# A change to a kernel

A Trainium2 kernel in Tile. Each change is traced through the code before it is run; then its result is given, and at the end why.

## The inputs

From the reference program:

~~~python
D_MODEL = 1024
BATCH = 1
SEQ = 256
DEPTH = 1
DEC_BATCH = 8
DEC_SEQ = 8
PAST_LEN = 1024
PAGE_SIZE = 128
MIX_WIDTH = D_MODEL
ATT_HEADS = 8
HEAD_DIM = 64
ATT_WIDTH = ATT_HEADS * HEAD_DIM
BLOCK = 256
TOPK = 3
QUERY_ROWS = 128
ROPE_THETA = 10000.0
SSM_HEADS = 8
SSM_HEAD_DIM = 64
SSM_INNER = SSM_HEADS * SSM_HEAD_DIM
SSM_GROUPS = 2
SSM_STATE = 128
CONV_W = 4
CONV_DIM = SSM_INNER + 2 * SSM_GROUPS * SSM_STATE
SSD_CHUNK = 128
IN_COLS = 3 * ATT_WIDTH + SSM_INNER + CONV_DIM + SSM_HEADS
MEM_LEN = 256
X_HEADS = 4
X_HEAD_DIM = 128
X_WIDTH = X_HEADS * X_HEAD_DIM
D_FF = 4 * D_MODEL
EPS = 1e-6
kernel_name = 'moba_ssd_parallel_hybrid_step'
~~~

The reference program's inputs, by name, type and shape:

~~~text
x_prompt: float32 [1, 256, 1024]
x_sample: float32 [8, 8, 1024]
mem_prompt: float32 [1, 256, 1024]
cache_k: float32 [1, 80, 128, 8, 64]
cache_v: float32 [1, 80, 128, 8, 64]
page_table: int32 [8, 8]
state_conv: float32 [1, 8, 3, 1024]
state_ssm: float32 [1, 8, 8, 64, 128]
cache_mem_k: float32 [1, 8, 256, 4, 128]
cache_mem_v: float32 [1, 8, 256, 4, 128]
ln_mix_g: float32 [1, 1024]
w_in: float32 [1, 1024, 3080]
q_norm_g: float32 [1, 64]
k_norm_g: float32 [1, 64]
conv_w: float32 [1, 4, 1024]
conv_b: float32 [1, 1024]
dt_bias: float32 [1, 8]
a_log: float32 [1, 8]
d_skip: float32 [1, 8]
ssm_norm_g: float32 [1, 512]
w_out: float32 [1, 1024, 1024]
ln_x_g: float32 [1, 1024]
ln_mem_g: float32 [1, 1024]
wq_x: float32 [1, 1024, 512]
wk_x: float32 [1, 1024, 512]
wv_x: float32 [1, 1024, 512]
qx_norm_g: float32 [1, 128]
kx_norm_g: float32 [1, 128]
wo_x: float32 [1, 512, 1024]
ln_mlp_g: float32 [1, 1024]
w_up: float32 [1, 1024, 4096]
w_down: float32 [1, 4096, 1024]
~~~

## The kernel

This version passes the check below. Parts that the changes do not touch are left out, as marked.

~~~python
from contextlib import ExitStack
import numpy as np
import concourse.bacc as bacc
import concourse.bass as bass
import concourse.tile as tile
from concourse import mybir
from concourse.bass_utils import run_bass_kernel_spmd
F32 = mybir.dt.float32
F32R = mybir.dt.float32r
I32 = mybir.dt.int32
AF = mybir.ActivationFunctionType
ALU = mybir.AluOpType
AX = mybir.AxisListType
P = 128
TP = 256
NB = 8
TS = 8
T = TP + NB * TS
NPAGE = 8
EPS = 1e-6
NEG = -1.0e30
MAGIC = float(0x5F3759DF)
CH = {}
# ... lines 24 to 28 left out
NCHUNK = _at
CST = {}
# ... lines 31 to 35 left out
NCST = _at
PRM = {}
# ... lines 38 to 41 left out
    PRM[_n] = (_at, _at + _c)
    _at += _c
NPRM = _at
NTMP = 12
NKV = 6
AHEAD = 2000
AHEAD2 = 400
def _constants():
    c = np.zeros((P, NCST), np.float32)
    i = np.arange(P)
    def put(name, a):
        lo, hi = CST[name]
        c[:, lo:hi] = a
# ... lines 55 to 59 left out
    bq, tq = (i % 32) // 16, i % 8
# ... lines 61 to 67 left out
    same = s[:, None] // TS == s[None, :] // TS
# ... lines 69 to 87 left out
    r = np.concatenate([np.tile(cos, (4, 1)), np.concatenate([-sin, sin, -sin, sin])], axis=1)
    return c, r.astype(np.float32)
def _rows(w):
    k, m = w.shape
    return w.reshape(k // P, P, m // P, P).transpose(2, 1, 0, 3)
def _layout(a):
# ... lines 94 to 118 left out
    def put(name, v):
        lo, hi = PRM[name]
        p[:, lo:hi] = v
    def cols(v):
        return v.reshape(-1, P).T
# ... lines 124 to 131 left out
    for n, s in (("qg", f["q_norm_g"][0]), ("kg", f["k_norm_g"][0])):
        put(n, np.tile(s, 2)[:, None])
        put(n + "s", np.tile(np.concatenate([s[32:], s[:32]]), 2)[:, None])
# ... lines 135 to 142 left out
_OUT = {"yT": (P, 8, T), "kT": (P, 4, T), "v": (T, 512), "conv": (P, 8, 27), "ssm_p": (P, 512),
        "ssm_s": (NB, P, 512), "mkT": (P, 4, 256), "mvo": (256, 512)}
def _body(tc, nc, I, O):
    V, A, G, S, PE = nc.vector, nc.scalar, nc.gpsimd, nc.sync, nc.tensor
    ctx = ExitStack()
    def pool(name, st=ctx, **kw):
        return st.enter_context(tc.tile_pool(name=name, bufs=1, **kw))
    uid = [0]
    def tl(pl, shape, tag, dt=F32, bufs=1):
        uid[0] += 1
        return pl.tile(shape, dt, tag=tag, name=f"{tag}_{uid[0]}", bufs=bufs)
    cp = pool("cst")
    wp = pool("wgt")
    bg = pool("big")
    tp_ = pool("tmp")
    psp = pool("ps", space=bass.MemoryType.PSUM)
    p1s = ExitStack()
    p1 = pool("p1", st=p1s, side="right")
    stA = ExitStack()
    sa = pool("sa", st=stA)
    def mm():
        return tl(psp, [P, 512], "mm", bufs=3)
    def ms():
        return tl(psp, [P, 512], "ms", bufs=3)
    def sc():
        return tl(psp, [P, 1024], "sc", bufs=1)
    def tm(n=512, dt=F32):
        return tl(tp_, [P, n], "t", dt, bufs=NTMP)
    def bigr():
        return tl(bg, [P, 8, T], "big", F32R, bufs=4)
    def bigf(shape=(P, 8, T)):
        return tl(bg, list(shape), "big", bufs=4)
    def kv(shape, dt=F32):
        return tl(p1, list(shape), "kv", dt, bufs=NKV)
    def pt_(shape):
        return tl(p1, list(shape), "p", bufs=4)
    def by_seq(ap):
        return ap.rearrange("p (b t) -> p b t", t=TS)
    def by_head(ap):
        return ap.rearrange("p (h q) -> p h q", q=64)
    prm = tl(cp, [P, NPRM], "prm")
    cst = tl(cp, [P, NCST], "cst")
    pt = tl(cp, [1, NB * NPAGE], "pt", I32)
    xT = bigf()
    raws = {}
    def load(i, ahead=True):
        with ExitStack() as st:
            if ahead:
                st.enter_context(tc.high_priority(offset=AHEAD))
            raws[i] = tl(wp, [P, 1024], "wr", bufs=4)
            S.dma_start(raws[i], I["w"][i])
    S.dma_start(prm, I["prm"])
    S.dma_start(xT[:, 0:2, :], I["xT"][:, 0:2, :])
    load(CH["q"], False)
    for h in range(1, 4):
        S.dma_start(xT[:, 2 * h:2 * h + 2, :], I["xT"][:, 2 * h:2 * h + 2, :])
    load(CH["q"] + 1, False)
    S.dma_start(cst, I["cst"])
    rc, rn = tm(264), tm(264)
# ... lines 202 to 204 left out
    def C(name):
        lo, hi = CST[name]
        return cst[:, lo:hi]
    def R(name):
        lo, hi = PRM[name]
        return prm[:, lo:hi]
    ident = C("ident")
    def transpose(out, in_):
        n = in_.shape[0]
        PE.transpose(out, in_, ident[:n, :n])
    def chunk(i):
        if i not in raws:
            load(i)
        raw = raws.pop(i)
        with tc.high_priority(offset=AHEAD2):
            hi = tl(wp, [P, 1024], "wh", F32R, bufs=3)
            A.activation(hi, raw, AF.Copy)
            lo = tl(wp, [P, 1024], "wl", F32R, bufs=3)
            V.tensor_tensor(lo, raw, hi, op=ALU.subtract)
        return hi, lo
    def gemm3(out, w, cols, xh, xl, start, stop):
        hi, lo = w
        PE.matmul(out, hi[:, cols], xh, start=start, stop=False)
        PE.matmul(out, hi[:, cols], xl, start=False, stop=False)
        PE.matmul(out, lo[:, cols], xh, start=False, stop=stop)
    def gemm_tile(i, xh, xl, n=T):
        ps = mm()
        w = chunk(i)
        for kt in range(8):
            gemm3(ps[:, :n], w, slice(kt * P, kt * P + P), xh[:, kt, :n], xl[:, kt, :n], kt == 0, kt == 7)
        return ps
    def rsqrt(out, x):
        t = tm(out.shape[-1])
        V.tensor_scalar(out.bitcast(I32), x.bitcast(I32), -0.5, MAGIC, op0=ALU.mult, op1=ALU.add)
        for _ in range(3):
            V.scalar_tensor_tensor(t, out, -0.5, out, op0=ALU.mult, op1=ALU.mult)
            V.tensor_tensor(t, t, x, op=ALU.mult)
            V.scalar_tensor_tensor(out, t, 1.5, out, op0=ALU.add, op1=ALU.mult)
    def square_sum(nps, g, x, sel, start, stop):
        n = x.shape[-1]
        sq = tm(n)
        A.activation(sq, x, AF.Square)
        PE.matmul(nps[32 * g:32 * g + 32, :n], sel, sq, start=start, stop=stop)
    def to_tokens(nps, n):
        s4 = tm(384)
        A.activation(s4[:, :n], nps[:, :n], AF.Copy)
        if n % P:
            G.memset(s4[:, n:], 0.0)
        tp = ms()
        nt = -(-n // P)
        for t in range(nt):
            transpose(tp[:, P * t:P * t + P], s4[:, P * t:P * t + P])
        return tp[:, :P * nt].rearrange("p (t r) -> p t r", r=P), nt
    def row_factor(rt, nps, n):
        tp, nt = to_tokens(nps, n)
        x = tm(nt)
        V.reduce_sum(x, tp[:, :, 0:P:32], axis=AX.X)
        V.tensor_scalar(x, x, 1.0 / 1024, EPS, op0=ALU.mult, op1=ALU.add)
        rsqrt(rt, x)
    def head_factor(f, nps, n, rows, r2, r):
        tp, nt = to_tokens(nps, n)
        w = f.shape[-1] // nt
        x = tm(nt * w)
        for t in range(nt):
            V.tensor_scalar(x[:, w * t:w * t + w], rows(tp[:, t, :]), r2[:, t:t + 1], EPS, op0=ALU.mult, op1=ALU.add)
        rsqrt(f, x)
        if r is not None:
            for t in range(nt):
                V.tensor_scalar(f[:, w * t:w * t + w], f[:, w * t:w * t + w], r[:, t:t + 1], None, op0=ALU.mult)
    def spread(cols, tiles):
        ps = ms()
        for i, t in enumerate(tiles):
            m = 64 if t == 2 else P
            transpose(ps[:, P * i:P * i + m], cols(t, m))
        return ps
    def row_spread(rt, n):
        rb = tl(p1, [P, T], "rb")
        ps = spread(lambda t, m: rt[:m, t:t + 1].broadcast_to((m, P)), range(-(-n // P)))
        A.activation(rb[:, :n], ps[:, :n], AF.Copy)
        return rb
    def split(h, l, x, kt, n, g):
        A.activation(h[:, kt, :n], x[:, kt, :], AF.Copy, scale=g)
        V.scalar_tensor_tensor(l[:, kt, :n], x[:, kt, :], g, h[:, kt, :n], op0=ALU.mult, op1=ALU.subtract)
# ... lines 288 to 309 left out
    kT = tl(p1, [P, 4, T], "kT")
    v_sb = tl(p1, [P, 3, 512], "v")
    def qk_tile(n, j, nps, ps=None):
# ... lines 313 to 320 left out
        fc, fs = fac[n]
        ro = kT[:, j, :] if n == "k" else tl(sa, [P, T], "ro", bufs=4)
        t2 = tm(T)
        for e, o, i, f in ((V, ro, u, fc), (G, t2, usw, fs)):
            e.tensor_tensor(o[:, :TP], i[:, :TP], f[:, :TP], op=ALU.mult)
            e.tensor_tensor(by_seq(o[:, TP:]), by_seq(i[:, TP:]), f[:, None, TP:].broadcast_to((P, NB, TS)), op=ALU.mult)
        V.tensor_tensor(ro, ro, t2, op=ALU.add)
        return ro
    def qk_factor(nps):
        f = tm(24)
        head_factor(f, nps, T, lambda a: a.rearrange("p (j c) -> p j c", c=32)[:, :, 0:2], r64, None)
        wide = []
        for t in range(3):
            w = tm()
            V.tensor_scalar(by_head(w), f[:, 8 * t:8 * t + 8, None].broadcast_to((P, 8, 64)), rt[:, t:t + 1], None, op0=ALU.mult)
            wide.append(w)
        return [spread(lambda t, m: wide[t][:m, P * j:P * j + P], range(3)) for j in range(4)]
    def q_done(ros, fac_ps):
        for j in range(4):
            ps = fac_ps[j]
            for h in range(2):
                a = slice(64 * h, 64 * h + 64)
                for b2 in range(2):
                    o = qs[a, j, :, 16 * b2 + 8 * h:16 * b2 + 8 * h + 8].rearrange("p (g b) t -> p g b t", b=2)[:, :, b2, :]
                    i0 = ros[j][a, TP:].rearrange("p (g b t) -> p g b t", b=2, t=TS)[:, :, b2, :]
                    i1 = ps[a, TP:T].rearrange("p (g b t) -> p g b t", b=2, t=TS)[:, :, b2, :]
                    V.tensor_tensor(o, i0, i1, op=ALU.mult)
                V.tensor_tensor(qz[a, j, h, :], ros[j][a, :TP], ps[a, :TP], op=ALU.mult)
    def k_done(fac_ps):
        for j in range(4):
            V.tensor_tensor(kT[:, j, :], kT[:, j, :], fac_ps[j][:, :T], op=ALU.mult)
        G.dma_start(O["kT"], kT)
    def v_part():
        pss = [mm() for _ in range(3)]
        for c in range(4):
            hi, lo = chunk(CH["v"] + c)
            for e in range(2):
                kt = 2 * c + e
                w = slice(512 * e, 512 * e + 512)
                for t in range(3):
                    m = P if t < 2 else 64
                    a = slice(t * P, t * P + m)
                    o = pss[t][:m, :]
                    PE.matmul(o, xh[:, kt, a], hi[:, w], start=kt == 0, stop=False)
                    PE.matmul(o, xh[:, kt, a], lo[:, w], start=False, stop=False)
                    PE.matmul(o, xl[:, kt, a], hi[:, w], start=False, stop=kt == 7)
        for t in range(3):
            m = P if t < 2 else 64
            A.activation(v_sb[:m, t, :], pss[t][:m, :], AF.Copy, scale=rt[:m, t:t + 1])
            G.dma_start(O["v"][t * P:t * P + m, :], v_sb[:m, t, :])
# ... lines 371 to 374 left out
    def dt_part():
        ps = ms()
        for kt in range(8):
            g = kt % 4
            PE.matmul(ps[32 * g:32 * g + 32, :T], wdt[:, kt, :], xT[:, kt, :], start=kt < 4, stop=kt >= 4)
        tp, _ = to_tokens(ps, T)
        raw = tm(24)
        V.reduce_sum(raw.rearrange("p (t h) -> p t h", t=3), tp.rearrange("p t (g c) -> p t c g", c=32)[:, :, 0:8, :], axis=AX.X)
        for t in range(3):
            c = slice(8 * t, 8 * t + 8)
            V.scalar_tensor_tensor(raw[:, c], raw[:, c], rt[:, t:t + 1], R("dt_bias"), op0=ALU.mult, op1=ALU.add)
        u = tm(24)
        A.activation(u, raw, AF.Abs)
        A.activation(u, u, AF.Exp, scale=-1.0)
        w = tm(24)
        V.tensor_scalar(w, u, 2.0, None, op0=ALU.add)
        V.reciprocal(w, w)
        V.tensor_tensor(u, u, w, op=ALU.mult)
        V.tensor_tensor(w, u, u, op=ALU.mult)
        p = tm(24)
        V.tensor_scalar(p, w, 1.0 / 17, None, op0=ALU.mult)
        for n in (15, 13, 11, 9, 7, 5, 3):
            V.scalar_tensor_tensor(p, p, 1.0 / n, w, op0=ALU.add, op1=ALU.mult)
        V.scalar_tensor_tensor(p, p, 1.0, u, op0=ALU.add, op1=ALU.mult)
        V.tensor_scalar(raw, raw, 0.0, None, op0=ALU.max)
        dt = tl(p1, [P, 24], "dt")
        V.scalar_tensor_tensor(dt, p, 2.0, raw, op0=ALU.mult, op1=ALU.add)
        ea = tm(8)
        A.activation(ea, R("a_log"), AF.Exp)
        da = tl(p1, [P, 24], "da")
        for t in range(3):
            V.scalar_tensor_tensor(da[:, 8 * t:8 * t + 8], dt[:, 8 * t:8 * t + 8], -1.0, ea, op0=ALU.mult, op1=ALU.mult)
        return dt, da
    def prompt_attn(j):
        av = ms()
        for h in range(2):
            o = mm()[:, 0:384]
            PE.matmul(o[:, 0:128], qz[:, j, h, 0:128], kT[:, j, 0:128], start=True, stop=True)
            PE.matmul(o[:, 128:384], qz[:, j, h, 128:256], kT[:, j, 0:256], start=True, stop=True)
            s = tm(384)
            V.tensor_tensor(s, o, C("cmask"), op=ALU.add)
            mx = tl(p1, [P, 2], "pmx", bufs=2)
            V.reduce_max(mx[:, 0:1], s[:, 0:128], axis=AX.X)
            V.reduce_max(mx[:, 1:2], s[:, 128:384], axis=AX.X)
            V.tensor_scalar(mx, mx, -0.125, None, op0=ALU.mult)
            sm = tl(p1, [P, 2], "psm", bufs=2)
            A.activation(s[:, 0:128], s[:, 0:128], AF.Exp, scale=0.125, bias=mx[:, 0:1], accum_out=sm[:, 0:1])
            A.activation(s[:, 128:384], s[:, 128:384], AF.Exp, scale=0.125, bias=mx[:, 1:2], accum_out=sm[:, 1:2])
            V.reciprocal(sm, sm)
            V.tensor_scalar(s[:, 0:128], s[:, 0:128], sm[:, 0:1], None, op0=ALU.mult)
            V.tensor_scalar(s[:, 128:384], s[:, 128:384], sm[:, 1:2], None, op0=ALU.mult)
            tp = ms()
            for e in range(3):
                transpose(tp[:, 128 * e:128 * e + 128], s[:, 128 * e:128 * e + 128])
            pT = tm(384)
            A.activation(pT, tp[:, 0:384], AF.Copy)
            c = slice(128 * j + 64 * h, 128 * j + 64 * h + 64)
            o = av[64 * h:64 * h + 64, :]
            PE.matmul(o[:, 0:256], v_sb[:, 0, c], pT[:, 0:256], start=True, stop=False)
            PE.matmul(o[:, 128:256], v_sb[:, 1, c], pT[:, 256:384], start=False, stop=True)
        V.tensor_copy(ay[:, j, 0:TP], av[:, 0:TP])
    last_page = []
    def pages(b):
        with ExitStack() as st:
            if last_page:
                st.enter_context(tc.issue_after(last_page[-1]))
            _, idx = nc.values_load_multi_w_load_instructions(
                pt[0:1, NPAGE * b:NPAGE * b + NPAGE], engines=[mybir.EngineType.SP], min_val=0,
                max_val=I["ckT"].shape[0] - 1,
                skip_runtime_bounds_check_because="the page table indexes the pool")
        def get(name, half):
            t = kv([P, 4, 512])
            for q in range(4):
                d = S.dma_start(t[:, q, :], I[name][bass.ds(idx[4 * half + q], 1)].rearrange("o p c -> p (o c)"))
                last_page.append(d.ins)
            return t
        return get
# ... lines 452 to 454 left out
        ps = sc()
# ... lines 456 to 468 left out
        return gets, ps, gs, m5
    def sample_attn(bp, gets, ps, gs, m5):
        b0 = 2 * bp
        ow = ms()
        for e in range(2):
            for j in range(4):
                PE.matmul(ow[32 * j:32 * j + 32, 0:64], qs[:, j, b0 + e, :], kT[:, j, TP:T], start=e == 0, stop=e == 1)
        po = tl(p1, [P, 64], "po", bufs=2)
        V.tensor_tensor(po, ow[:, 0:64], C("omask")[:, 64 * bp:64 * bp + 64], op=ALU.add)
        V.reduce_max(m5[:, 4:5], po, axis=AX.X)
        b5 = tl(p1, [P, 5], "b5", bufs=2)
        t1 = tl(p1, [P, 1], "t1", bufs=2)
        t4 = tl(p1, [P, 4], "t4", bufs=2)
        V.tensor_reduce(t1, gs, axis=AX.X, op=ALU.min)
        V.scalar_tensor_tensor(t4, gs, t1, C("idx"), op0=ALU.is_equal, op1=ALU.mult)
        V.reduce_max(t1, t4, axis=AX.X)
        V.tensor_scalar(b5[:, 0:4], t4, t1, NEG, op0=ALU.is_equal, op1=ALU.mult)
        G.memset(b5[:, 4:5], 0.0)
        V.tensor_tensor(m5, m5, b5, op=ALU.add)
        V.reduce_max(t1, m5, axis=AX.X)
        V.tensor_scalar(t1, t1, -0.125, None, op0=ALU.mult)
        V.tensor_scalar(b5, b5, t1, None, op0=ALU.add)
        sm = tl(p1, [P, 5], "sm", bufs=2)
        pr = pt_([P, 1088])
        pT = pt_([P, 9, P])
        for n in range(4):
            A.activation(pr[:, 256 * n:256 * n + 256], ps[:, 256 * n:256 * n + 256], AF.Exp, scale=0.125,
                         bias=b5[:, n:n + 1], accum_out=sm[:, n:n + 1])
            if n % 2 == 1:
                q = n // 2
                tp = ms()
                for e in range(4):
                    transpose(tp[:, 128 * e:128 * e + 128], pr[:, 512 * q + 128 * e:512 * q + 128 * e + 128])
                V.tensor_copy(pT[:, 4 * q:4 * q + 4, :], tp.rearrange("p (a b) -> p a b", b=P))
        A.activation(pr[:, 1024:1088], po, AF.Exp, scale=0.125, bias=b5[:, 4:5], accum_out=sm[:, 4:5])
        tp = ms()
        transpose(tp[:64, 0:128], pr[:, 1024:1088])
        A.activation(pT[:64, 8, :], tp[:64, 0:128], AF.Copy)
        rs = tl(p1, [P, 1], "rs", bufs=2)
        V.reduce_sum(rs, sm, axis=AX.X)
        V.reciprocal(rs, rs)
        yv = ms()
        for e in range(2):
            for half in range(2):
                vb = gets[e]("cv", half)
                for q in range(4):
                    for j in range(4):
                        PE.matmul(yv[32 * j:32 * j + 32, 128 * e:128 * e + 128], pT[:, 4 * half + q, 32 * j:32 * j + 32],
                                  vb[:, q, 128 * j:128 * j + 128], start=half == 0 and q == 0, stop=False)
            for j in range(4):
                PE.matmul(yv[32 * j:32 * j + 32, 128 * e:128 * e + 128], pT[:64, 8, 32 * j:32 * j + 32],
                          v_sb[:64, 2, 128 * j:128 * j + 128], start=False, stop=True)
        yn = tm(256)
        A.activation(yn, yv[:, 0:256], AF.Copy, scale=rs)
        tp = ms()
        for e in range(2):
            transpose(tp[:, 128 * e:128 * e + 128], yn[:, 128 * e:128 * e + 128])
        for h in range(2):
            a = slice(64 * h, 64 * h + 64)
            for e in range(2):
                o = ay[a, 0:4, TP + 16 * bp + 8 * e:TP + 16 * bp + 8 * e + 8]
# ... lines 530 to 545 left out
    stB = ExitStack()
    sb = pool("sb", st=stB, reuse_waits="tile")
    z = tl(sb, [P, 4, T], "z")
    def z_tile(j):
        ps = gemm_tile(CH["z"] + j, xh, xl)
        hz = tm(T)
        V.scalar_tensor_tensor(hz, ps[:, :T], 0.5, rb, op0=ALU.mult, op1=ALU.mult)
        th = tm(T)
        A.activation(th, hz, AF.Tanh)
        V.scalar_tensor_tensor(z[:, j, :], th, 1.0, hz, op0=ALU.add, op1=ALU.mult)
# ... lines 556 to 568 left out
        ps = gemm_tile(CH["xbc"] + m, xh, xl)
        raw = tm(347)
# ... lines 571 to 583 left out
        def smp(t):
            return t[:, 256:344].rearrange("p (b t) -> p b t", t=11)[:, :, 3:11]
        V.scalar_tensor_tensor(cv[:, m, :TP], th[:, :TP], 1.0, y[:, :TP], op0=ALU.add, op1=ALU.mult)
        V.scalar_tensor_tensor(by_seq(cv[:, m, TP:]), smp(th), 1.0, smp(y), op0=ALU.add, op1=ALU.mult)
    def ssd_tok(t):
        m = P if t < 2 else 64
        a = slice(t * P, t * P + m)
        ps = ms()
        for j in range(4):
            transpose(ps[:m, 128 * j:128 * j + 128], cv[:, j, a])
        xd = tm()
        V.tensor_tensor(by_head(xd[:m]), by_head(ps[:m]), dt[:m, 8 * t:8 * t + 8, None].broadcast_to((m, 8, 64)), op=ALU.mult)
        ps = ms()
        for g in range(2):
            transpose(ps[:m, 128 * g:128 * g + 128], cv[:, 4 + g, a])
        bt = tm(256)
        A.activation(bt[:m], ps[:m, 0:256], AF.Copy)
        return xd, bt
    def ssd_mix(t, tri, gt, n):
        a = slice(t * P, t * P + n)
        dat = da[:n, 8 * t:8 * t + 8]
        rr = pt_([P, 8, n])
        G.tensor_tensor(rr[:n], tri[:n, None, :].broadcast_to((n, 8, n)), dat[:, :, None].broadcast_to((n, 8, n)), op=ALU.mult)
        rf = rr.rearrange("p h l -> p (h l)")
        dec = pt_([P, 8, n])
        df = dec.rearrange("p h l -> p (h l)")
        for c in range(0, 8 * n, 512):
            sg = ms()
            PE.matmul(sg[:n, :], gt[:n, :n], rf[:n, c:c + 512], start=True, stop=True)
            A.activation(df[:n, c:c + 512], sg[:n, :], AF.Exp)
        gp = ms()
        for g in range(2):
            PE.matmul(gp[:n, n * g:n * g + n], cv[:, 4 + g, a], cv[:, 6 + g, a], start=True, stop=True)
        gm = tm(2 * n).rearrange("p (g l) -> p g l", g=2)
        V.tensor_tensor(gm[:n], gp[:n, 0:2 * n].rearrange("p (g l) -> p g l", g=2), tri[:n, None, :].broadcast_to((n, 2, n)), op=ALU.mult)
        tail = tm(8)
        if n == P:
            V.tensor_copy(tail, dec[:, :, n - 1])
        else:
            tp = ms()
            PE.matmul(tp[:n, 0:8], gt[:n, :n], dat, start=True, stop=True)
            A.activation(tail[:n], tp[:n, 0:8], AF.Exp)
        for g in range(2):
            V.tensor_tensor(rr[:n, 4 * g:4 * g + 4, :], dec[:n, 4 * g:4 * g + 4, :], gm[:n, g:g + 1, :].broadcast_to((n, 4, n)), op=ALU.mult)
        dab = None
        if t:
            dab = tm()
            G.tensor_copy(by_head(dab[:n]), dat[:, :, None].broadcast_to((n, 8, 64)))
        return a, rr, tail, dab
    def ssd_y(t, a, rr, xd, dab, tri, n, inter):
        for j in range(4):
            yp = ms()
            for h in range(2):
                PE.matmul(yp[64 * h:64 * h + 64, 0:n], xd[:n, 128 * j + 64 * h:128 * j + 64 * h + 64], rr[:n, 2 * j + h, :],
                          start=True, stop=True)
            o = ay[:, 4 + j, a]
            V.scalar_tensor_tensor(o, cv[:, j, a], R("d_skip")[:, j:j + 1], yp[:, 0:n], op0=ALU.mult, op1=ALU.add)
            if inter is None:
                continue
            ec = ms()
            PE.matmul(ec[:, 0:n], dab[:n, 128 * j:128 * j + 128], tri[:n, :n], start=True, stop=True)
            es = tm(n)
            A.activation(es, ec[:, 0:n], AF.Exp)
            V.tensor_tensor(es, es, inter(j), op=ALU.mult)
            V.tensor_tensor(o, o, es, op=ALU.add)
    def state_step(bt, xw, n):
        hp = ms()
        for g in range(2):
            PE.matmul(hp[:, 256 * g:256 * g + 256], bt[:n, 128 * g:128 * g + 128], xw[:n, 256 * g:256 * g + 256], start=True, stop=True)
        return hp
    def weigh(xd, tail, n):
        xw = tm()
        G.tensor_tensor(by_head(xw[:n]), by_head(xd[:n]), tail[:n, :, None].broadcast_to((n, 8, 64)), op=ALU.mult)
        return xw
    def ssd_prompt():
        h = None
        for t in range(2):
            xd, bt = ssd_tok(t)
            a, rr, tail, dab = ssd_mix(t, C("tri"), C("gt"), P)
            xw = weigh(xd, tail, P)
            if t == 0:
                hp = state_step(bt, xw, P)
                h = tm()
                A.activation(h, hp, AF.Copy)
                ssd_y(t, a, rr, xd, dab, C("tri"), P, None)
            else:
                def inter(j, h=h, a=a):
                    ip = ms()
                    PE.matmul(ip[:, 0:P], h[:, 128 * j:128 * j + 128], cv[:, 6 + j // 2, a], start=True, stop=True)
                    return ip[:, 0:P]
                ssd_y(t, a, rr, xd, dab, C("tri"), P, inter)
                hp = state_step(bt, xw, P)
                ep = ms()
                PE.matmul(ep[:, 0:8], C("ones"), da[:, 8 * t:8 * t + 8], start=True, stop=True)
                el = tm(8)
                A.activation(el, ep[:, 0:8], AF.Exp)
                h2 = tm()
                G.tensor_tensor(by_head(h2), by_head(h), el[:, :, None].broadcast_to((P, 8, 64)), op=ALU.mult)
                V.tensor_tensor(h2, h2, hp, op=ALU.add)
                G.dma_start(O["ssm_p"], h2)
    def ssd_sample():
        t, n = 2, 64
        xd, bt = ssd_tok(t)
        tri, gt = C("tri_s"), C("gt_s")
        a, rr, tail, dab = ssd_mix(t, tri, gt, n)
        cpd = tl(sb, [P, 2, NB, 32], "cpd")
        G.memset(cpd, 0.0)
        for g in range(2):
            for b in range(4):
                G.tensor_copy(cpd[:, g, b::4, 8 * b:8 * b + 8], by_seq(cv[:, 6 + g, TP:])[:, b::4, :])
        dbb = tm(64).rearrange("p (b h) -> p b h", b=NB)
        V.tensor_tensor(dbb[:n], C("bmask")[:n, :, None].broadcast_to((n, NB, 8)),
                        da[:n, None, 16:24].broadcast_to((n, NB, 8)), op=ALU.mult)
        ep = ms()
        PE.matmul(ep[:, 0:64], C("ones")[:n, :], dbb[:n].rearrange("p b h -> p (b h)"), start=True, stop=True)
        el = tm(64)
        A.activation(el, ep[:, 0:64], AF.Exp)
        yi = ms()
        h0s = []
        for half in range(2):
            h0 = kv([P, 4, 512])
            S.dma_start(h0, I["h0"][4 * half:4 * half + 4].rearrange("b p c -> p b c"))
            h0s.append(h0)
        for b4 in range(4):
            for g in range(2):
                for bg_ in range(2):
                    q = 2 * g + bg_
                    PE.matmul(yi[32 * q:32 * q + 32, 0:256], cpd[:, g, 4 * bg_ + b4, :], h0s[bg_][:, b4, 256 * g:256 * g + 256],
                              start=b4 == 0, stop=b4 == 3)
        ys = tm(256)
        A.activation(ys, yi[:, 0:256], AF.Copy)
        tp = ms()
        for i in range(2):
            transpose(tp[:, 128 * i:128 * i + 128], ys[:, 128 * i:128 * i + 128])
        yt = tm(256)
        V.tensor_copy(yt, tp[:, 0:256])
        def inter(j):
            g, i = j // 2, j % 2
            return yt[:, 128 * i + 64 * g:128 * i + 64 * g + 64]
        ssd_y(t, a, rr, xd, dab, tri, n, inter)
        xw = weigh(xd, tail, n)
        for b in range(NB):
            bm = tm(256)
            G.tensor_scalar(bm[:n], bt[:n], C("bmask")[:n, b:b + 1], None, op0=ALU.mult)
            hp = state_step(bm, xw, n)
            h2 = tm()
            G.tensor_tensor(by_head(h2), by_head(h0s[b // 4][:, b % 4, :]), el[:, 8 * b:8 * b + 8, None].broadcast_to((P, 8, 64)), op=ALU.mult)
            V.tensor_tensor(h2, h2, hp, op=ALU.add)
            G.dma_start(O["ssm_s"][b], h2)
    def gated_norm():
        gp = ms()
        for j in range(4):
            V.tensor_tensor(ay[:, 4 + j, :], ay[:, 4 + j, :], z[:, j, :], op=ALU.mult)
            square_sum(gp, j, ay[:, 4 + j, :], C("ones")[:, 0:32], True, True)
        f = tm(6)
        x = tm(6)
        tp, _ = to_tokens(gp, T)
        V.reduce_sum(x, tp[:, :, 0:P:32].rearrange("p t (g e) -> p t g e", e=2), axis=AX.X)
        V.tensor_scalar(x, x, 1.0 / 256, EPS, op0=ALU.mult, op1=ALU.add)
        rsqrt(f, x)
        for g in range(2):
            ps = spread(lambda t, m: f[:m, 2 * t + g:2 * t + g + 1].broadcast_to((m, P)), range(3))
            for j in (2 * g, 2 * g + 1):
                V.scalar_tensor_tensor(ay[:, 4 + j, :], ay[:, 4 + j, :], R("g_ssm")[:, j:j + 1], ps[:, :T], op0=ALU.mult, op1=ALU.mult)
# ... lines 748 to 762 left out
    def residual(m, ps, h, l, g, nps):
        V.tensor_tensor(xT[:, m, :], ps[:, :T], xT[:, m, :], op=ALU.add)
        if h is None:
            return
        split(h, l, xT, m, T, g[:, m:m + 1])
        square_sum(nps, m % 4, xT[:, m, :], C("ones")[:, 0:32], m < 4, m >= 4)
# ... lines 769 to 775 left out
    XS = 128.0 ** -0.5
    raw = kv([P, 2048])
    qx = raw[:, 0:1024].rearrange("p (h t) -> p h t", h=4)
    qxs = raw[:, 1024:2048].rearrange("p (h b c) -> p h b c", h=4, b=NB)
    G.memset(qxs, 0.0)
    us = tm(256).rearrange("p (h t) -> p h t", h=4)
    nps = ms()
    for h in range(4):
        ps = gemm_tile(CH["qx"] + h, x2h, x2l)
        square_sum(nps, h, ps[:, :T], C("ones")[:, 0:32], True, True)
        V.tensor_scalar(qx[:, h, :], ps[:, :TP], R("qxg"), None, op0=ALU.mult)
        V.tensor_scalar(us[:, h, :], ps[:, TP:T], R("qxg"), None, op0=ALU.mult)
    fq = tl(p1, [P, 12], "fq")
    head_factor(fq, nps, T, lambda a: a[:, 0:P:32], r128, rt2)
    for h in range(4):
        ps = spread(lambda t, m: fq[:m, 4 * t + h:4 * t + h + 1].broadcast_to((m, P)), (2,))
# ... lines 792 to 794 left out
    V.tensor_scalar(fx, fq, XS, None, op0=ALU.mult)
    oh, ol = bigr(), bigr()
    def softmax_rows(ps, mx, sm, p, scales):
        n = len(scales)
        V.reduce_max(mx[:, :n], ps.rearrange("p (a k) -> p a k", k=256), axis=AX.X)
        for e, s in enumerate(scales):
            V.tensor_scalar(mx[:, e:e + 1], mx[:, e:e + 1], s, -1.0, op0=ALU.mult, op1=ALU.mult)
        for e, s in enumerate(scales):
            c = slice(256 * e, 256 * e + 256)
            A.activation(p[:, c], ps[:, c], AF.Exp, scale=s, bias=mx[:, e:e + 1], accum_out=sm[:, e:e + 1])
        V.reciprocal(sm[:, :n], sm[:, :n])
        for e in range(n):
            c = slice(256 * e, 256 * e + 256)
            V.tensor_scalar(p[:, c], p[:, c], sm[:, e:e + 1], None, op0=ALU.mult)
    def cross_sample(g):
        ps = ms()
        for b in range(4):
            mk = kv([P, 1024])
            S.dma_start(mk, I["mk"][4 * g + b])
            for h in range(4):
                PE.matmul(ps[32 * h:32 * h + 32, 0:256], qxs[:, h, 4 * g + b, :], mk[:, 256 * h:256 * h + 256], start=b == 0, stop=b == 3)
        mx = tl(p1, [P, 2], "pmx", bufs=2)
        sm = tl(p1, [P, 2], "psm", bufs=2)
        p = tm(256)
        softmax_rows(ps[:, 0:256], mx, sm, p, [XS])
        tp = ms()
        for k in range(2):
            transpose(tp[:, 128 * k:128 * k + 128], p[:, 128 * k:128 * k + 128])
        pT = tm(256)
        A.activation(pT, tp[:, 0:256], AF.Copy)
        yv = ms()
        for b in range(4):
            vb = kv([P, 2, 512])
            S.dma_start(vb, I["mv"][4 * g + b].rearrange("p (k c) -> p k c", k=2))
            for k in range(2):
                for h in range(4):
                    PE.matmul(yv[32 * h:32 * h + 32, 128 * b:128 * b + 128], pT[:, 128 * k + 32 * h:128 * k + 32 * h + 32],
                              vb[:, k, 128 * h:128 * h + 128], start=k == 0, stop=k == 1)
        ys = tm()
        A.activation(ys, yv, AF.Copy)
        tp = ms()
        for b in range(4):
            transpose(tp[:, 128 * b:128 * b + 128], ys[:, 128 * b:128 * b + 128])
        for b in range(4):
            c = TP + 32 * g + 8 * b
# ... lines 840 to 861 left out
        ps = gemm_tile(CH["kx"] + h, mh, ml, 256)
# ... lines 863 to 867 left out
        ps = spread(lambda t, m: fm[:m, 4 * t + h:4 * t + h + 1].broadcast_to((m, P)), range(2))
        V.tensor_tensor(mkT[:, h, :], mkT[:, h, :], ps[:, :256], op=ALU.mult)
    G.dma_start(O["mkT"], mkT)
    def cross_scores(h):
        ps = ms()
        for q in range(2):
            PE.matmul(ps[:, 256 * q:256 * q + 256], qx[:, h, 128 * q:128 * q + 128], mkT[:, h, :], start=True, stop=True)
        mx = tl(p1, [P, 2], "pmx", bufs=2)
        sm = tl(p1, [P, 2], "psm", bufs=2)
        p = tm()
        softmax_rows(ps, mx, sm, p, [fx[:, 4 * q + h:4 * q + h + 1] for q in range(2)])
        tp = ms()
        for q in range(2):
            for k in range(2):
                transpose(tp[:, 256 * k + 128 * q:256 * k + 128 * q + 128], p[:, 256 * q + 128 * k:256 * q + 128 * k + 128])
        pT = tm()
        A.activation(pT, tp, AF.Copy)
        return pT
    pTs = [cross_scores(h) for h in range(4)]
    pss = [mm() for _ in range(2)]
    for c in range(4):
        hi, lo = chunk(CH["vx"] + c)
# ... lines 890 to 901 left out
        av = ms()
# ... lines 903 to 919 left out
    ps = spread(lambda t, m: rt3[:m, t:t + 1].broadcast_to((m, P)), range(3))
# ... lines 921 to 927 left out
        ps = gemm_tile(CH["up"] + m, x3h, x3l)
# ... lines 929 to 935 left out
        ps = mm()
# ... lines 937 to 959 left out
def kernel(**inputs):
    arrays = _layout(inputs)
    nc = bacc.Bacc("TRN2", target_bir_lowering=False, num_devices=1)
    ins = {k: nc.dram_tensor(k, a.shape, mybir.dt.from_np(a.dtype), kind="ExternalInput").ap() for k, a in arrays.items()}
    outs = {k: nc.dram_tensor("out_" + k, s, F32, kind="ExternalOutput").ap() for k, s in _OUT.items()}
    with tile.TileContext(nc) as tc:
        _body(tc, nc, ins, outs)
    r = run_bass_kernel_spmd(nc, [arrays], core_ids=[0])
    return _unlayout({k: np.asarray(r.results[0]["out_" + k]) for k in _OUT})
~~~

## The check

Each version is built for the chip and then run in the instruction-level simulator with its race detector on. The run must end, and the outputs must be finite and agree with the reference within bounds. A version can fail by a data race, a semaphore race, a deadlock, NaN or inf, wrong values, a read of memory that it has not written, or a refusal by the build. The simulator fills memory that was never written with NaN and refuses most reads of bytes that still belong to an earlier tile. Tile gives a tile its slot at its first write; tiles of one tag take their slots in the order in which the code first writes them, while other ready work may be reordered; a deadlock over slots is found when the kernel is built. The race detector takes semaphore waits and drains, with what follows from them, as order. Queue order serves between TensorE's matmuls and transposes, except in the row-tile case below; on another engine it does not order a compute instruction's write after an earlier compute instruction's read, whatever the distance. It also counts as data races, when nothing orders them, two engines on one PSUM bank and 32-partition quadrant, reads included; two matmuls from different row tiles of one tiling mode into one bank and quadrant; and two Pool instructions in which different Q7 cores both read or both write the same 16 partitions, the cores being counted from each operand's start partition. A wait on an engine's compute instruction covers its earlier compute instructions. Most reads of SBUF or PSUM bytes last written under another tensor's name are refused, padding included.

## Change 1, to the kernel above

~~~diff
--- before.py
+++ after.py
@@ -42,7 +42,9 @@
     PRM[_n] = (_at, _at + _c)
     _at += _c
 NPRM = _at
-NTMP = 12
+NT = 7
+NTQ = 3
+NTS = 4
 NKV = 6
 AHEAD = 2000
 AHEAD2 = 400
@@ -161,13 +163,21 @@
     stA = ExitStack()
     sa = pool("sa", st=stA)
     def mm():
-        return tl(psp, [P, 512], "mm", bufs=3)
+        return tl(psp, [P, 512], "mm", bufs=2)
     def ms():
-        return tl(psp, [P, 512], "ms", bufs=3)
+        return tl(psp, [P, 512], "ms", bufs=2)
+    def sa_ps():
+        return tl(psp, [P, 512], "as", bufs=2)
     def sc():
         return tl(psp, [P, 1024], "sc", bufs=1)
-    def tm(n=512, dt=F32):
-        return tl(tp_, [P, n], "t", dt, bufs=NTMP)
+    def tm(n, dt=F32):
+        return tl(tp_, [P, n], "t", dt, bufs=NT)
+    def tq(n=384):
+        return tl(tp_, [P, n], "tq", bufs=NTQ)
+    def ts(n=512):
+        return tl(tp_, [P, n], "ts", bufs=NTS)
+    def ti(n):
+        return tl(tp_, [P, n], "ti", bufs=16)
     def bigr():
         return tl(bg, [P, 8, T], "big", F32R, bufs=4)
     def bigf(shape=(P, 8, T)):
@@ -175,7 +185,7 @@
     def kv(shape, dt=F32):
         return tl(p1, list(shape), "kv", dt, bufs=NKV)
     def pt_(shape):
-        return tl(p1, list(shape), "p", bufs=4)
+        return tl(p1, list(shape), "p", bufs=3)
     def by_seq(ap):
         return ap.rearrange("p (b t) -> p b t", t=TS)
     def by_head(ap):
@@ -189,7 +199,7 @@
         with ExitStack() as st:
             if ahead:
                 st.enter_context(tc.high_priority(offset=AHEAD))
-            raws[i] = tl(wp, [P, 1024], "wr", bufs=4)
+            raws[i] = tl(wp, [P, 1024], "wr", bufs=3)
             S.dma_start(raws[i], I["w"][i])
     S.dma_start(prm, I["prm"])
     S.dma_start(xT[:, 0:2, :], I["xT"][:, 0:2, :])
@@ -234,7 +244,7 @@
             gemm3(ps[:, :n], w, slice(kt * P, kt * P + P), xh[:, kt, :n], xl[:, kt, :n], kt == 0, kt == 7)
         return ps
     def rsqrt(out, x):
-        t = tm(out.shape[-1])
+        t = ti(out.shape[-1])
         V.tensor_scalar(out.bitcast(I32), x.bitcast(I32), -0.5, MAGIC, op0=ALU.mult, op1=ALU.add)
         for _ in range(3):
             V.scalar_tensor_tensor(t, out, -0.5, out, op0=ALU.mult, op1=ALU.mult)
@@ -246,7 +256,7 @@
         A.activation(sq, x, AF.Square)
         PE.matmul(nps[32 * g:32 * g + 32, :n], sel, sq, start=start, stop=stop)
     def to_tokens(nps, n):
-        s4 = tm(384)
+        s4 = tq(384)
         A.activation(s4[:, :n], nps[:, :n], AF.Copy)
         if n % P:
             G.memset(s4[:, n:], 0.0)
@@ -257,14 +267,14 @@
         return tp[:, :P * nt].rearrange("p (t r) -> p t r", r=P), nt
     def row_factor(rt, nps, n):
         tp, nt = to_tokens(nps, n)
-        x = tm(nt)
+        x = ti(nt)
         V.reduce_sum(x, tp[:, :, 0:P:32], axis=AX.X)
         V.tensor_scalar(x, x, 1.0 / 1024, EPS, op0=ALU.mult, op1=ALU.add)
         rsqrt(rt, x)
     def head_factor(f, nps, n, rows, r2, r):
         tp, nt = to_tokens(nps, n)
         w = f.shape[-1] // nt
-        x = tm(nt * w)
+        x = ti(nt * w)
         for t in range(nt):
             V.tensor_scalar(x[:, w * t:w * t + w], rows(tp[:, t, :]), r2[:, t:t + 1], EPS, op0=ALU.mult, op1=ALU.add)
         rsqrt(f, x)
@@ -327,17 +337,17 @@
         V.tensor_tensor(ro, ro, t2, op=ALU.add)
         return ro
     def qk_factor(nps):
-        f = tm(24)
+        f = ti(24)
         head_factor(f, nps, T, lambda a: a.rearrange("p (j c) -> p j c", c=32)[:, :, 0:2], r64, None)
         wide = []
         for t in range(3):
-            w = tm()
+            w = ts()
             V.tensor_scalar(by_head(w), f[:, 8 * t:8 * t + 8, None].broadcast_to((P, 8, 64)), rt[:, t:t + 1], None, op0=ALU.mult)
             wide.append(w)
-        return [spread(lambda t, m: wide[t][:m, P * j:P * j + P], range(3)) for j in range(4)]
+        return lambda j: spread(lambda t, m: wide[t][:m, P * j:P * j + P], range(3))
     def q_done(ros, fac_ps):
         for j in range(4):
-            ps = fac_ps[j]
+            ps = fac_ps(j)
             for h in range(2):
                 a = slice(64 * h, 64 * h + 64)
                 for b2 in range(2):
@@ -348,10 +358,10 @@
                 V.tensor_tensor(qz[a, j, h, :], ros[j][a, :TP], ps[a, :TP], op=ALU.mult)
     def k_done(fac_ps):
         for j in range(4):
-            V.tensor_tensor(kT[:, j, :], kT[:, j, :], fac_ps[j][:, :T], op=ALU.mult)
+            V.tensor_tensor(kT[:, j, :], kT[:, j, :], fac_ps(j)[:, :T], op=ALU.mult)
         G.dma_start(O["kT"], kT)
     def v_part():
-        pss = [mm() for _ in range(3)]
+        pss = [mm(), mm(), ms()]
         for c in range(4):
             hi, lo = chunk(CH["v"] + c)
             for e in range(2):
@@ -378,20 +388,20 @@
             g = kt % 4
             PE.matmul(ps[32 * g:32 * g + 32, :T], wdt[:, kt, :], xT[:, kt, :], start=kt < 4, stop=kt >= 4)
         tp, _ = to_tokens(ps, T)
-        raw = tm(24)
+        raw = ti(24)
         V.reduce_sum(raw.rearrange("p (t h) -> p t h", t=3), tp.rearrange("p t (g c) -> p t c g", c=32)[:, :, 0:8, :], axis=AX.X)
         for t in range(3):
             c = slice(8 * t, 8 * t + 8)
             V.scalar_tensor_tensor(raw[:, c], raw[:, c], rt[:, t:t + 1], R("dt_bias"), op0=ALU.mult, op1=ALU.add)
-        u = tm(24)
+        u = ti(24)
         A.activation(u, raw, AF.Abs)
         A.activation(u, u, AF.Exp, scale=-1.0)
-        w = tm(24)
+        w = ti(24)
         V.tensor_scalar(w, u, 2.0, None, op0=ALU.add)
         V.reciprocal(w, w)
         V.tensor_tensor(u, u, w, op=ALU.mult)
         V.tensor_tensor(w, u, u, op=ALU.mult)
-        p = tm(24)
+        p = ti(24)
         V.tensor_scalar(p, w, 1.0 / 17, None, op0=ALU.mult)
         for n in (15, 13, 11, 9, 7, 5, 3):
             V.scalar_tensor_tensor(p, p, 1.0 / n, w, op0=ALU.add, op1=ALU.mult)
@@ -399,19 +409,19 @@
         V.tensor_scalar(raw, raw, 0.0, None, op0=ALU.max)
         dt = tl(p1, [P, 24], "dt")
         V.scalar_tensor_tensor(dt, p, 2.0, raw, op0=ALU.mult, op1=ALU.add)
-        ea = tm(8)
+        ea = ti(8)
         A.activation(ea, R("a_log"), AF.Exp)
         da = tl(p1, [P, 24], "da")
         for t in range(3):
             V.scalar_tensor_tensor(da[:, 8 * t:8 * t + 8], dt[:, 8 * t:8 * t + 8], -1.0, ea, op0=ALU.mult, op1=ALU.mult)
         return dt, da
     def prompt_attn(j):
-        av = ms()
+        pTs = []
         for h in range(2):
-            o = mm()[:, 0:384]
+            o = ms()[:, 0:384]
             PE.matmul(o[:, 0:128], qz[:, j, h, 0:128], kT[:, j, 0:128], start=True, stop=True)
             PE.matmul(o[:, 128:384], qz[:, j, h, 128:256], kT[:, j, 0:256], start=True, stop=True)
-            s = tm(384)
+            s = tq()
             V.tensor_tensor(s, o, C("cmask"), op=ALU.add)
             mx = tl(p1, [P, 2], "pmx", bufs=2)
             V.reduce_max(mx[:, 0:1], s[:, 0:128], axis=AX.X)
@@ -426,12 +436,14 @@
             tp = ms()
             for e in range(3):
                 transpose(tp[:, 128 * e:128 * e + 128], s[:, 128 * e:128 * e + 128])
-            pT = tm(384)
+            pT = tq()
             A.activation(pT, tp[:, 0:384], AF.Copy)
-            c = slice(128 * j + 64 * h, 128 * j + 64 * h + 64)
-            o = av[64 * h:64 * h + 64, :]
-            PE.matmul(o[:, 0:256], v_sb[:, 0, c], pT[:, 0:256], start=True, stop=False)
-            PE.matmul(o[:, 128:256], v_sb[:, 1, c], pT[:, 256:384], start=False, stop=True)
+            pTs.append(pT)
+        av = ms()
+        for n, c0, c1, v0 in ((0, 0, 256, 0), (1, 128, 256, 256)):
+            for h in range(2):
+                c = slice(128 * j + 64 * h, 128 * j + 64 * h + 64)
+                PE.matmul(av[64 * h:64 * h + 64, c0:c1], v_sb[:, n, c], pTs[h][:, v0:v0 + c1 - c0], start=n == 0, stop=n == 1)
         V.tensor_copy(ay[:, j, 0:TP], av[:, 0:TP])
     last_page = []
     def pages(b):
@@ -469,7 +481,7 @@
         return gets, ps, gs, m5
     def sample_attn(bp, gets, ps, gs, m5):
         b0 = 2 * bp
-        ow = ms()
+        ow = sa_ps()
         for e in range(2):
             for j in range(4):
                 PE.matmul(ow[32 * j:32 * j + 32, 0:64], qs[:, j, b0 + e, :], kT[:, j, TP:T], start=e == 0, stop=e == 1)
@@ -496,18 +508,18 @@
                          bias=b5[:, n:n + 1], accum_out=sm[:, n:n + 1])
             if n % 2 == 1:
                 q = n // 2
-                tp = ms()
+                tp = sa_ps()
                 for e in range(4):
                     transpose(tp[:, 128 * e:128 * e + 128], pr[:, 512 * q + 128 * e:512 * q + 128 * e + 128])
                 V.tensor_copy(pT[:, 4 * q:4 * q + 4, :], tp.rearrange("p (a b) -> p a b", b=P))
         A.activation(pr[:, 1024:1088], po, AF.Exp, scale=0.125, bias=b5[:, 4:5], accum_out=sm[:, 4:5])
-        tp = ms()
+        tp = sa_ps()
         transpose(tp[:64, 0:128], pr[:, 1024:1088])
         A.activation(pT[:64, 8, :], tp[:64, 0:128], AF.Copy)
         rs = tl(p1, [P, 1], "rs", bufs=2)
         V.reduce_sum(rs, sm, axis=AX.X)
         V.reciprocal(rs, rs)
-        yv = ms()
+        yv = sa_ps()
         for e in range(2):
             for half in range(2):
                 vb = gets[e]("cv", half)
@@ -518,9 +530,9 @@
             for j in range(4):
                 PE.matmul(yv[32 * j:32 * j + 32, 128 * e:128 * e + 128], pT[:64, 8, 32 * j:32 * j + 32],
                           v_sb[:64, 2, 128 * j:128 * j + 128], start=False, stop=True)
-        yn = tm(256)
+        yn = tl(p1, [P, 256], "yn")
         A.activation(yn, yv[:, 0:256], AF.Copy, scale=rs)
-        tp = ms()
+        tp = sa_ps()
         for e in range(2):
             transpose(tp[:, 128 * e:128 * e + 128], yn[:, 128 * e:128 * e + 128])
         for h in range(2):
@@ -591,21 +603,21 @@
         ps = ms()
         for j in range(4):
             transpose(ps[:m, 128 * j:128 * j + 128], cv[:, j, a])
-        xd = tm()
+        xd = ts()
         V.tensor_tensor(by_head(xd[:m]), by_head(ps[:m]), dt[:m, 8 * t:8 * t + 8, None].broadcast_to((m, 8, 64)), op=ALU.mult)
         ps = ms()
         for g in range(2):
             transpose(ps[:m, 128 * g:128 * g + 128], cv[:, 4 + g, a])
-        bt = tm(256)
+        bt = ts(256)
         A.activation(bt[:m], ps[:m, 0:256], AF.Copy)
         return xd, bt
     def ssd_mix(t, tri, gt, n):
         a = slice(t * P, t * P + n)
         dat = da[:n, 8 * t:8 * t + 8]
-        rr = pt_([P, 8, n])
+        rr = tl(sb, [P, 8, n], "rr", bufs=2)
         G.tensor_tensor(rr[:n], tri[:n, None, :].broadcast_to((n, 8, n)), dat[:, :, None].broadcast_to((n, 8, n)), op=ALU.mult)
         rf = rr.rearrange("p h l -> p (h l)")
-        dec = pt_([P, 8, n])
+        dec = tl(sb, [P, 8, n], "rr", bufs=2)
         df = dec.rearrange("p h l -> p (h l)")
         for c in range(0, 8 * n, 512):
             sg = ms()
@@ -614,9 +626,9 @@
         gp = ms()
         for g in range(2):
             PE.matmul(gp[:n, n * g:n * g + n], cv[:, 4 + g, a], cv[:, 6 + g, a], start=True, stop=True)
-        gm = tm(2 * n).rearrange("p (g l) -> p g l", g=2)
+        gm = ts(2 * n).rearrange("p (g l) -> p g l", g=2)
         V.tensor_tensor(gm[:n], gp[:n, 0:2 * n].rearrange("p (g l) -> p g l", g=2), tri[:n, None, :].broadcast_to((n, 2, n)), op=ALU.mult)
-        tail = tm(8)
+        tail = ti(8)
         if n == P:
             V.tensor_copy(tail, dec[:, :, n - 1])
         else:
@@ -627,7 +639,7 @@
             V.tensor_tensor(rr[:n, 4 * g:4 * g + 4, :], dec[:n, 4 * g:4 * g + 4, :], gm[:n, g:g + 1, :].broadcast_to((n, 4, n)), op=ALU.mult)
         dab = None
         if t:
-            dab = tm()
+            dab = ts()
             G.tensor_copy(by_head(dab[:n]), dat[:, :, None].broadcast_to((n, 8, 64)))
         return a, rr, tail, dab
     def ssd_y(t, a, rr, xd, dab, tri, n, inter):
@@ -642,7 +654,7 @@
                 continue
             ec = ms()
             PE.matmul(ec[:, 0:n], dab[:n, 128 * j:128 * j + 128], tri[:n, :n], start=True, stop=True)
-            es = tm(n)
+            es = ts(n)
             A.activation(es, ec[:, 0:n], AF.Exp)
             V.tensor_tensor(es, es, inter(j), op=ALU.mult)
             V.tensor_tensor(o, o, es, op=ALU.add)
@@ -652,7 +664,7 @@
             PE.matmul(hp[:, 256 * g:256 * g + 256], bt[:n, 128 * g:128 * g + 128], xw[:n, 256 * g:256 * g + 256], start=True, stop=True)
         return hp
     def weigh(xd, tail, n):
-        xw = tm()
+        xw = ts()
         G.tensor_tensor(by_head(xw[:n]), by_head(xd[:n]), tail[:n, :, None].broadcast_to((n, 8, 64)), op=ALU.mult)
         return xw
     def ssd_prompt():
@@ -663,7 +675,7 @@
             xw = weigh(xd, tail, P)
             if t == 0:
                 hp = state_step(bt, xw, P)
-                h = tm()
+                h = tl(sb, [P, 512], "hst")
                 A.activation(h, hp, AF.Copy)
                 ssd_y(t, a, rr, xd, dab, C("tri"), P, None)
             else:
@@ -675,9 +687,9 @@
                 hp = state_step(bt, xw, P)
                 ep = ms()
                 PE.matmul(ep[:, 0:8], C("ones"), da[:, 8 * t:8 * t + 8], start=True, stop=True)
-                el = tm(8)
+                el = ti(8)
                 A.activation(el, ep[:, 0:8], AF.Exp)
-                h2 = tm()
+                h2 = ts()
                 G.tensor_tensor(by_head(h2), by_head(h), el[:, :, None].broadcast_to((P, 8, 64)), op=ALU.mult)
                 V.tensor_tensor(h2, h2, hp, op=ALU.add)
                 G.dma_start(O["ssm_p"], h2)
@@ -686,17 +698,17 @@
         xd, bt = ssd_tok(t)
         tri, gt = C("tri_s"), C("gt_s")
         a, rr, tail, dab = ssd_mix(t, tri, gt, n)
-        cpd = tl(sb, [P, 2, NB, 32], "cpd")
+        cpd = ts().rearrange("p (g b c) -> p g b c", g=2, b=NB)
         G.memset(cpd, 0.0)
         for g in range(2):
             for b in range(4):
                 G.tensor_copy(cpd[:, g, b::4, 8 * b:8 * b + 8], by_seq(cv[:, 6 + g, TP:])[:, b::4, :])
-        dbb = tm(64).rearrange("p (b h) -> p b h", b=NB)
+        dbb = ts(64).rearrange("p (b h) -> p b h", b=NB)
         V.tensor_tensor(dbb[:n], C("bmask")[:n, :, None].broadcast_to((n, NB, 8)),
                         da[:n, None, 16:24].broadcast_to((n, NB, 8)), op=ALU.mult)
         ep = ms()
         PE.matmul(ep[:, 0:64], C("ones")[:n, :], dbb[:n].rearrange("p b h -> p (b h)"), start=True, stop=True)
-        el = tm(64)
+        el = ts(64)
         A.activation(el, ep[:, 0:64], AF.Exp)
         yi = ms()
         h0s = []
@@ -710,12 +722,12 @@
                     q = 2 * g + bg_
                     PE.matmul(yi[32 * q:32 * q + 32, 0:256], cpd[:, g, 4 * bg_ + b4, :], h0s[bg_][:, b4, 256 * g:256 * g + 256],
                               start=b4 == 0, stop=b4 == 3)
-        ys = tm(256)
+        ys = ts(256)
         A.activation(ys, yi[:, 0:256], AF.Copy)
         tp = ms()
         for i in range(2):
             transpose(tp[:, 128 * i:128 * i + 128], ys[:, 128 * i:128 * i + 128])
-        yt = tm(256)
+        yt = ts(256)
         V.tensor_copy(yt, tp[:, 0:256])
         def inter(j):
             g, i = j // 2, j % 2
@@ -723,10 +735,10 @@
         ssd_y(t, a, rr, xd, dab, tri, n, inter)
         xw = weigh(xd, tail, n)
         for b in range(NB):
-            bm = tm(256)
+            bm = ts(256)
             G.tensor_scalar(bm[:n], bt[:n], C("bmask")[:n, b:b + 1], None, op0=ALU.mult)
             hp = state_step(bm, xw, n)
-            h2 = tm()
+            h2 = ts()
             G.tensor_tensor(by_head(h2), by_head(h0s[b // 4][:, b % 4, :]), el[:, 8 * b:8 * b + 8, None].broadcast_to((P, 8, 64)), op=ALU.mult)
             V.tensor_tensor(h2, h2, hp, op=ALU.add)
             G.dma_start(O["ssm_s"][b], h2)
@@ -735,8 +747,8 @@
         for j in range(4):
             V.tensor_tensor(ay[:, 4 + j, :], ay[:, 4 + j, :], z[:, j, :], op=ALU.mult)
             square_sum(gp, j, ay[:, 4 + j, :], C("ones")[:, 0:32], True, True)
-        f = tm(6)
-        x = tm(6)
+        f = ti(6)
+        x = ti(6)
         tp, _ = to_tokens(gp, T)
         V.reduce_sum(x, tp[:, :, 0:P:32].rearrange("p t (g e) -> p t g e", e=2), axis=AX.X)
         V.tensor_scalar(x, x, 1.0 / 256, EPS, op0=ALU.mult, op1=ALU.add)
@@ -778,7 +790,7 @@
     qx = raw[:, 0:1024].rearrange("p (h t) -> p h t", h=4)
     qxs = raw[:, 1024:2048].rearrange("p (h b c) -> p h b c", h=4, b=NB)
     G.memset(qxs, 0.0)
-    us = tm(256).rearrange("p (h t) -> p h t", h=4)
+    us = tl(p1, [P, 256], "yn").rearrange("p (h t) -> p h t", h=4)
     nps = ms()
     for h in range(4):
         ps = gemm_tile(CH["qx"] + h, x2h, x2l)
@@ -815,12 +827,12 @@
                 PE.matmul(ps[32 * h:32 * h + 32, 0:256], qxs[:, h, 4 * g + b, :], mk[:, 256 * h:256 * h + 256], start=b == 0, stop=b == 3)
         mx = tl(p1, [P, 2], "pmx", bufs=2)
         sm = tl(p1, [P, 2], "psm", bufs=2)
-        p = tm(256)
+        p = ts(256)
         softmax_rows(ps[:, 0:256], mx, sm, p, [XS])
         tp = ms()
         for k in range(2):
             transpose(tp[:, 128 * k:128 * k + 128], p[:, 128 * k:128 * k + 128])
-        pT = tm(256)
+        pT = ts(256)
         A.activation(pT, tp[:, 0:256], AF.Copy)
         yv = ms()
         for b in range(4):
@@ -830,7 +842,7 @@
                 for h in range(4):
                     PE.matmul(yv[32 * h:32 * h + 32, 128 * b:128 * b + 128], pT[:, 128 * k + 32 * h:128 * k + 32 * h + 32],
                               vb[:, k, 128 * h:128 * h + 128], start=k == 0, stop=k == 1)
-        ys = tm()
+        ys = ts()
         A.activation(ys, yv, AF.Copy)
         tp = ms()
         for b in range(4):
@@ -874,13 +886,13 @@
             PE.matmul(ps[:, 256 * q:256 * q + 256], qx[:, h, 128 * q:128 * q + 128], mkT[:, h, :], start=True, stop=True)
         mx = tl(p1, [P, 2], "pmx", bufs=2)
         sm = tl(p1, [P, 2], "psm", bufs=2)
-        p = tm()
+        p = ts()
         softmax_rows(ps, mx, sm, p, [fx[:, 4 * q + h:4 * q + h + 1] for q in range(2)])
         tp = ms()
         for q in range(2):
             for k in range(2):
                 transpose(tp[:, 256 * k + 128 * q:256 * k + 128 * q + 128], p[:, 256 * q + 128 * k:256 * q + 128 * k + 128])
-        pT = tm()
+        pT = ts()
         A.activation(pT, tp, AF.Copy)
         return pT
     pTs = [cross_scores(h) for h in range(4)]
~~~

### Trace

1. The hunks, in order.
 - Constants: `NTMP` becomes `NT = 7`, `NTQ = 3`, `NTS = 4`.
 - PSUM tags: `mm` 3→2, `ms` 3→2, new `as` with 2, `sc` unchanged.
 - SBUF helpers: `tm` loses its default and has 7 slots; `tq` has 3; `ts` has 4; `ti` has 16.
 - `p` 4→3 and `wr` 4→3.
 - `rsqrt`, `row_factor`, `head_factor` and `dt_part` use `ti`; `to_tokens` uses `tq`.
 - `qk_factor`: `wide` in `ts`, and it returns a function; `q_done` and `k_done` call it.
 - `v_part`: `pss = [mm(), mm(), ms()]`.
 - `prompt_attn`: scores in `ms`, `s` and `pT` in `tq`, value matmuls after both heads.
 - `sample_attn`: PSUM from `as`, `yn` in its own tag.
 - SSD code: `xd`, `bt`, `gm`, `dab`, `es`, `xw`, `h2`, `cpd`, `dbb`, `el` (sample), `ys`, `yt`, `bm` in `ts`; `rr` and `dec` in a two-slot `rr` tag; `h` in `hst`.
 - `gated_norm` uses `ti`; `us` uses `yn`; the cross attention uses `ts`.

2. PSUM space. A [128, 512] fp32 tile is 2048 bytes, one bank. Before: 3 + 3 + 2 = 8 banks. After: 2 + 2 + 2 + 2 = 8. The Trainium skill gives 8 banks per partition, so this fits.

3. SBUF space. The old `t` tag took 12 × 2048 = 24576 bytes. Now `ts` takes 4 × 2048 = 8192 and `tq` 3 × 1536 = 4608. The largest printed `tm` is 347 floats, 1388 bytes padded to 1408, 7 × 1408 = 9856, and `ti` is small. `p` loses 4608 and `wr` 4096; `rr` adds 8192, `hst` 2048 and `yn` 1024; `cpd` leaves `sb`. Growth is small and the total cannot be formed with lines left out. A bare `tm()` in an unseen line cannot be checked.

4. `qk_factor`. Are four spreads in two `ms` slots a problem? Each `fac_ps(j)` is now made directly before its readers. Spread 2 waits for the readers of spread 0, which do not depend on any later spread. The three `wide` tiles fit in four `ts` slots, and the next call's tiles wait only for earlier transposes. The deferred lambda closes over `wide`, local to that call. This closes.

5. `v_part` holds one `ms` tile across four chunks. `chunk` takes no PSUM tile, and the accumulation needs no second `ms` tile, so the hold ends with the three activations.

6. `prompt_attn`, tag `tq`: s0, pT0, s1, pT1 against three slots. s0 is last read by its three transposes, before `A.activation(pT, tp[:, 0:384], AF.Copy)`. So pT1 can take s0's slot. In `ms` the order is o0, tp0, o1, tp1, av; each o ends at the `cmask` add and each tp at the copy to pT. The two heads write different column halves of `av`, with a full K of 128 rows, so there is one row tile. The accumulation over columns 0:256 then 128:256 is the same as before per quadrant. No cycle here.

7. `ssd_prompt`, t = 0, tag `ts` with 4 slots. First writes: xd0, bt0, gm0 (no dab because `if t:` is false), xw0. All four fit at once. `state_step(bt, xw, P)` frees bt0 and xw0; the `rr` multiplies free gm0; `ssd_y` with `inter` None frees xd0. `continue` skips `es`. The first trip ends with all four slots free.

8. `ssd_prompt`, t = 1. First writes in `ts`: xd1, bt1, gm1, dab1 fill the four slots. gm1 ends at
 `V.tensor_tensor(rr[:n, 4 * g:4 * g + 4, :], dec..., gm...)`,
 which does not need a later `ts` tile. xw1 from `weigh` takes that slot. Held now: xd1, bt1, dab1, xw1.
 The next first write is `es = ts(n)`, in `ssd_y` at j = 0. Which of the four can be released before it?

9. Their last readers:
 - xd1 is read by `PE.matmul(yp[...], xd[:n, 128 * j + 64 * h...], ...)` for j = 0 to 3.
 - dab1 is read by `PE.matmul(ec[:, 0:n], dab[:n, 128 * j:128 * j + 128], ...)` for j = 0 to 3.
 - bt1 and xw1 are read by `hp = state_step(bt, xw, P)`, after `ssd_y` in this branch.
 Could the scheduler move these readers ahead of `es`? Each needs a fresh `ms` tile, and that tag now has two slots. Its first writes go in the order yp0, ec0, ip0, yp1, ec1, ip1, ..., then hp.

10. `ms` by hand: yp0 and ec0 occupy the two slots. yp0 is freed by `V.scalar_tensor_tensor(o, cv[:, j, a], ..., yp[:, 0:n], ...)`, which needs no `ts` tile. ip0 takes that slot. ec0 is freed only after `A.activation(es, ec[:, 0:n], AF.Exp)`, and ip0 only after `V.tensor_tensor(es, es, inter(j), op=ALU.mult)`. Both need `es`. So yp1 gets no slot, and everything later in `ms` is behind it: the matmuls for j = 1 to 3 and `state_step`.
 The cycle: es0 waits for a `ts` slot from xd1, dab1, bt1 or xw1; each waits for an `ms` tile at or after yp1; yp1 waits for ec0 or ip0; both wait for es0. Reordering other ready work cannot break it.

11. Does slot size or another pool relieve it? `ts(n)` is 512 bytes for n = 128, but a tag shares its `bufs` slots sized to the largest tile, so four slots are four tiles. `h` sits in `hst` and `el` in `ti`; neither counts among the four. The finding stands: a cycle over slots.

12. `ssd_sample` repeats the fault. xd, bt, gm, dab fill `ts`; cpd takes gm's slot; `dbb = ts(64)` is the fifth live tile. xd, bt and dab are used later. cpd ends at the `yi` matmuls, but `yi = ms()` comes after `ep = ms()` in that tag, and ep's first write reads dbb. That is a second, independent cycle.

13. `cross_scores`: at pT3 the slots hold pT0, pT1, pT2 and p3. p3 is last read by transposes into `tp`, before the copy into pT3, so that slot comes free and this place closes. In `sample_attn` the `p` tag at 3 takes pr, pT, then the next pr; the second pT waits for the first pr, freed by its own transposes. Parts of the sample path are left out and are not relied on.

14. Weighing. The two slot cycles follow from printed lines and hold on every schedule allowed. They would be found during the build's scheduling, before any run could show a race or a value. A space refusal is the only competitor, and the sums in step 3 point to little growth. The forecast is a deadlock over the four `ts` slots, met in `ssd_y` at t = 1 of `ssd_prompt` or in the equal cycle of `ssd_sample`.

Verdict before the run: it deadlocks (chance of passing: 3 in 100).

### Result

The version deadlocked.

~~~text
DeadlockException: Deadlock detected!
Tile wh_541_3010 (needed by I-3011, InstActivation from kernel.py::231) is waiting for a slot of tag 'wh' of pool 'wgt' (bufs=3); all of that tag's slots are held by wh_526_2899, wh_531_2936, wh_536_2973.
Tile wr_555_3119 (needed by I-3120, InstDMACopy from kernel.py::203) is waiting for a slot of tag 'wr' of pool 'wgt' (bufs=3); all of that tag's slots are held by wr_540_3008, wr_545_3045, wr_550_3082.
Tile mm_534_2970 (needed by I-2977, InstMatmult from kernel.py::237) is waiting for a slot of tag 'mm' of pool 'ps' (bufs=2); all of that tag's slots are held by mm_524_2896, mm_529_2933.
Tile ts_429_2576 (needed by I-2577, InstActivation from kernel.py::658) is waiting for a slot of tag 'ts' of pool 'tmp' (bufs=4); all of that tag's slots are held by ts_415_2541, ts_417_2546, ts_425_2566, ts_426_2568.
Tile ms_431_2582 (needed by I-2583, InstMatmult from kernel.py::649) is waiting for a slot of tag 'ms' of pool 'ps' (bufs=2); all of that tag's slots are held by ms_428_2574, ms_430_2578.
Tile kv_609_3437 (needed by I-3438, InstDMACopy from kernel.py::825) is waiting for a slot of tag 'kv' of pool 'p1' (bufs=6); all of that tag's slots are held by kv_464_2677, kv_465_2679, kv_570_3216, kv_606_3419, kv_607_3425, kv_608_3431.
If the tiles on a line above must be live at the same time, raise bufs= for their tag or give some of them another tag.
  line 977, in kernel: with tile.TileContext(nc) as tc:
~~~

## Trying a fix

Steps 8 to 10 found this: `ts_415`, `ts_417`, `ts_425`, `ts_426` are xd, bt, dab, xw; `ts_429` is es; `ms_428` and `ms_430` are ec0 and ip0, blocking yp1, `ms_431`. Step 12's sample cycle also needs short tiles off `ts`: move es, dbb, el to `tm`.

~~~diff
--- before.py
+++ after.py
@@ -655,5 +655,5 @@
             ec = ms()
             PE.matmul(ec[:, 0:n], dab[:n, 128 * j:128 * j + 128], tri[:n, :n], start=True, stop=True)
-            es = ts(n)
+            es = tm(n)
             A.activation(es, ec[:, 0:n], AF.Exp)
             V.tensor_tensor(es, es, inter(j), op=ALU.mult)
@@ -704,10 +704,10 @@
             for b in range(4):
                 G.tensor_copy(cpd[:, g, b::4, 8 * b:8 * b + 8], by_seq(cv[:, 6 + g, TP:])[:, b::4, :])
-        dbb = ts(64).rearrange("p (b h) -> p b h", b=NB)
+        dbb = tm(64).rearrange("p (b h) -> p b h", b=NB)
         V.tensor_tensor(dbb[:n], C("bmask")[:n, :, None].broadcast_to((n, NB, 8)),
                         da[:n, None, 16:24].broadcast_to((n, NB, 8)), op=ALU.mult)
         ep = ms()
         PE.matmul(ep[:, 0:64], C("ones")[:n, :], dbb[:n].rearrange("p b h -> p (b h)"), start=True, stop=True)
-        el = ts(64)
+        el = tm(64)
         A.activation(el, ep[:, 0:64], AF.Exp)
         yi = ms()
~~~

In program order `ts` then peaks at four: xd, bt, dab, xw in the prompt; xd, bt, dab and one of cpd, ys, yt in the sample; bt, xw, bm, h2 at its end. The `t` tag gains at most two live tiles, each no larger than 128 floats, so its space likely stays unchanged. Later left-out lines may hide another cycle, above all if `cross_sample` runs while `pTs` holds all four slots. A pass is more likely than not. Chance of passing: 72 in 100.

The patched version passed the check.

The run passed, so no slot cycle is left in the build and no race or wrong value showed in the simulator; it was not run on a chip. The patch cures the fault: `es` no longer needs a `ts` slot. It gives up a part of the split, since three tiles return to the seven-slot `t` tag and share it with other temporaries. Raising `NTS` to 6 would also serve by the printed counts, if the space allows. No run tested a hunk alone.

## Why change 1 failed

The rule that decides the case comes from the check: tiles of one tag are first written in code order, so a later tile whose use would free a slot cannot overtake a waiting one.

The kernel before the change had the same order of uses. There these tiles came from `tm`, and its `NTMP = 12` slots gave `es` a place.

On a chip. The build stops while the instructions are being ordered, so no program exists and nothing reaches a chip.

The trace in hindsight. Steps 8 to 10 decided it, and they hold. Step 6 misnames the halves of `av`: `av[64 * h:64 * h + 64, c0:c1]` gives the two heads different partitions and the same columns of the tile. The result settles the choice left in step 14: the cycle met is that of `ssd_prompt`. Step 12's second cycle is sound by the code, but no run met it alone; the patched version lacks it, because `dbb` takes no `ts` slot. Step 3's space doubt and step 13's sample path touch left-out lines. The patched version passed with about the same space, so the change's space total fits and the sample path closes.

To carry over. When a shared tile tag is split into smaller ones, count per tag the tiles whose last reader comes after the next first write.
